# A change to a kernel

A Trainium2 kernel in Tile. Each change is traced through the code before it is run; then its result is given, and at the end why.

## The inputs

From the reference program:

~~~python
D_MODEL = 1024
BATCH = 1
SEQ = 1024
DEPTH = 1
NSA_HEADS = 8
NSA_KV_GROUPS = 2
NSA_HPG = NSA_HEADS // NSA_KV_GROUPS
NSA_HEAD_DIM = 64
N_NSA_BRANCH = 3
CMP_LEN = 32
CMP_STRIDE = 16
CMP_HIDDEN = 128
SLC_LEN = 64
SLC_TOPK = 16
WINDOW = 512
Q_BLOCK = 128
FORCE_SCORE = 1.0e4
GLA_HEADS = 4
GLA_DK = 64
GLA_DV = 128
GLA_GATE_RANK = 16
GLA_GATE_TAU = 16.0
GLA_CHUNK = 64
ROPE_THETA = 500000.0
ROPE_DIM = NSA_HEAD_DIM // 4
D_FF = (8 * D_MODEL + 3 * 256 - 1) // (3 * 256) * 256
EPS = 1e-6
NEG_INF = -1e30
NSA_Q_COLS = NSA_HEADS * NSA_HEAD_DIM
NSA_KV_COLS = N_NSA_BRANCH * 2 * NSA_KV_GROUPS * NSA_HEAD_DIM
NSA_GATE_COLS = NSA_HEADS * N_NSA_BRANCH
GLA_QK_COLS = GLA_HEADS * GLA_DK
GLA_V_COLS = GLA_HEADS * GLA_DV
MERGE_COLS = 2 * D_MODEL
IN_COLS = NSA_Q_COLS + NSA_KV_COLS + NSA_GATE_COLS + 2 * GLA_QK_COLS + 2 * GLA_V_COLS + GLA_GATE_RANK + MERGE_COLS
kernel_name = 'hybrid_nsa_gla_gated_merge_block'
_drawn_inputs = setup_inputs
def setup_inputs(seed: int = 0) -> dict:
    key = jax.random.key(seed)
    ks = jax.random.split(key, 20)
    L = DEPTH
    def nrm(k, shape, scale):
        return jax.random.normal(k, shape, jnp.float32) * scale
    flat_blk = CMP_LEN * NSA_HEAD_DIM
    return {
        'x': nrm(ks[0], (BATCH, SEQ, D_MODEL), 1.0),
        'norm_mix': 1.0 + nrm(ks[1], (L, D_MODEL), 0.02),
        'w_in': nrm(ks[2], (L, D_MODEL, IN_COLS), D_MODEL ** -0.5),
        'cmp_pe_k': nrm(ks[3], (L, CMP_LEN, NSA_HEAD_DIM), 0.1),
        'cmp_pe_v': nrm(ks[4], (L, CMP_LEN, NSA_HEAD_DIM), 0.1),
        'cmp_k_w1': nrm(ks[5], (L, flat_blk, CMP_HIDDEN), flat_blk ** -0.5),
        'cmp_k_w2': nrm(ks[6], (L, CMP_HIDDEN, NSA_HEAD_DIM), CMP_HIDDEN ** -0.5),
        'cmp_v_w1': nrm(ks[7], (L, flat_blk, CMP_HIDDEN), flat_blk ** -0.5),
        'cmp_v_w2': nrm(ks[8], (L, CMP_HIDDEN, NSA_HEAD_DIM), CMP_HIDDEN ** -0.5),
        'gla_gate_w2': nrm(ks[9], (L, GLA_GATE_RANK, GLA_QK_COLS), GLA_GATE_RANK ** -0.5),
        'gla_gate_b': nrm(ks[10], (L, GLA_QK_COLS), 0.1),
        'gla_norm': 1.0 + nrm(ks[11], (L, GLA_DV), 0.02),
        'w_up_nsa': nrm(ks[12], (L, NSA_Q_COLS, D_MODEL), NSA_Q_COLS ** -0.5),
        'w_up_gla': nrm(ks[13], (L, GLA_V_COLS, D_MODEL), GLA_V_COLS ** -0.5),
        'w_out': nrm(ks[14], (L, D_MODEL, D_MODEL), D_MODEL ** -0.5),
        'norm_ffn': 1.0 + nrm(ks[15], (L, D_MODEL), 0.02),
        'w_ffn_gate': nrm(ks[16], (L, D_MODEL, D_FF), D_MODEL ** -0.5),
        'w_ffn_up': nrm(ks[17], (L, D_MODEL, D_FF), D_MODEL ** -0.5),
        'w_ffn_down': nrm(ks[18], (L, D_FF, D_MODEL), D_FF ** -0.5),
        'norm_final': 1.0 + nrm(ks[19], (D_MODEL,), 0.02),
    }
def setup_inputs(seed=0):
    import zlib
    import numpy as np
    out = dict(_drawn_inputs(seed))
    spreads = {}
    factors = {'norm_mix': 3.578,
     'cmp_pe_k': 8.0,
     'cmp_pe_v': 20.92,
     'gla_gate_b': 3.536,
     'gla_norm': 7.603,
     'norm_ffn': 11.771,
     'norm_final': 8.021}
    for name, (base, spread) in spreads.items():
        noise = np.random.default_rng([zlib.crc32(name.encode()), seed]).standard_normal(out[name].shape)
        drawn = base * np.exp(spread * noise) if base else spread * noise
        out[name] = jnp.asarray(drawn.astype(out[name].dtype))
    for name, factor in factors.items():
        out[name] = (out[name] * factor).astype(out[name].dtype)
    return out
~~~

## The kernel

This version passes the check below. Parts that the changes do not touch are left out, as marked.

~~~python
from collections import deque
from contextlib import ExitStack
import numpy as np
import concourse.bass as bass
import concourse.tile as tile
from concourse import mybir
from concourse._compat import with_exitstack
F32 = mybir.dt.float32
F32R = mybir.dt.float32r
BF = mybir.dt.bfloat16
U8 = mybir.dt.uint8
AF = mybir.ActivationFunctionType
OP = mybir.AluOpType
AX = mybir.AxisListType.X
T, D, DFF = 1024, 1024, 2816
NK, NB, NF, NM = D // 128, T // 128, DFF // 128, D // 128
# ... lines 17 to 24 left out
NP, MH = NF // 2, NM // 2
# ... lines 26 to 58 left out
class Fill:
# ... lines 60 to 71 left out
    def cost(self):
        return sum(c for c, _ in self.q)
# ... lines 74 to 79 left out
NBIG, NMID, NSMALL = 16, 10, 8
NU, FINE = 4, 3
class Plan:
    def __init__(self, brs, fill, unit):
        self.fill, self.unit = fill, unit
        self.t, self.free = 0.0, dict(A=0.0, D=0.0, P=0.0)
# ... lines 86 to 93 left out
        for b in brs:
            if (b.g, b.i) != seen:
                seen = (b.g, b.i)
                self.prep.append((*seen, len(self.scores)))
            for fn, n in b.scores():
                self.scores.append((b, fn, n))
            b.ready = None
            ts = b.turns()
            for k, (fn, n) in enumerate(ts):
                self.turns.append((b, fn, n, k == len(ts) - 1))
# ... lines 104 to 108 left out
    def prepare(self):
        u = self.prep.popleft()[:2]
        self.unit(*u)
        t = self.on("D", self.t, 404.0)
        t = self.on("P", t, 2061.0)
        t = self.on("D", t, 808.0)
        self.known[u] = self.on("P", t, 2748.0)
# ... lines 116 to 122 left out
        held = 0 if b.br == 0 else 1
# ... lines 124 to 126 left out
    def score(self):
# ... lines 128 to 138 left out
        t = self.on("D", self.t, 65 + 1.041 * w * m)
        t = self.on("A", max(t, pf), m * (237 + 0.833 * w))
        self.s.append(t + LAT)
        self.s.sort()
        t = self.on("D", t, 150.0)
        t = max(self.on("D", t, 130 + 0.52 * w if b.br else 330.0), self.on("A", t, 187 + 0.833 * w) if b.br and n == 2 else 0.0)
# ... lines 145 to 153 left out
    def turn(self):
        b, fn, n, last = self.turns.popleft()
        later = fn()
# ... lines 157 to 159 left out
        t = self.on("D", t, 68 + 267.0 * n)
        self.tb.append(t + LAT)
        self.tb.sort()
        self.pend.append((t + LAT, later, n, b, last))
        if last and b.br:
            self.p += [self.t + LAT] * (1 if b.nkb <= PAIR else 2)
    def value_at(self):
        if not self.pend:
            return None
        t, _, _, b, _ = self.pend[0]
        return max(t, self.o) if b.br == 0 and b.j == 0 else t
    def value(self):
        _, later, n, b, last = self.pend.popleft()
        later()
        self.t += 218.0 * n if b.br else 436.0
        if last and b.br == 2 and b.j == 1:
            t = self.on("A", self.t, 478.0)
            t = self.on("D", t, 670.0)
            self.o = t + LAT
    def run(self):
        ops = dict(T=(self.turn_at, self.turn), S=(self.score_at, self.score), P=(self.value_at, self.value))
        while self.scores or self.turns or self.pend:
            at = {k: ops[k][0]() for k in ops}
            now = [k for k in ops if at[k] is not None and at[k] <= self.t]
            if now:
                ops[now[0]][1]()
                continue
            nxt = min((v, k) for k, v in at.items() if v is not None)
            if self.fill.q and self.d <= self.t and nxt[0] > self.t + WAIT:
                cost, fn = self.fill.q.popleft()
                self.t += cost
                said = fn()
                if said == "pause":
                    self.d = self.on("A", self.t, 478.0) + LAT
                elif said in ("part", "load"):
                    self.d = self.t + (LOADED if said == "load" else LOADED / 2)
                    self.on("A", self.t + 2500.0, 1040.0)
                continue
            self.t = nxt[0] if not self.fill.q or nxt[0] <= self.t + WAIT else min(nxt[0], self.d)
@with_exitstack
def layer_kernel(ctx, tc, a, outT):
    nc = tc.nc
# ... lines 202 to 211 stand in the diff
            banks["open"].close()
        banks["open"] = ExitStack()
        banks["pool"] = banks["open"].enter_context(
            tc.tile_pool(name=nm, bufs=1, space=bass.MemoryType.PSUM, reuse_waits="tile"))
        banks["tags"] = tags
    def bank(tag, n=512):
        return banks["pool"].tile([128, n], F32, name=tag, bufs=banks["tags"][tag])
    ctx.callback(lambda: banks["open"].close())
    ctx.enter_context(tc.manual_schedule(engines={mybir.EngineType.PE}))
    def ps_s():
        return bank("s", 1024)
    def ps_t():
        return bank("t")
    def ps_o():
        return bank("o")
    def ps_d():
        return bank("d")
    def ps_m():
        return bank("m")
    psum("pp1", m=2, t=4, o=1, d=1)
    def big(nm, dt=F32, shape=(1024,)):
        return sb.tile([128, *shape], dt, name=nm, tag="c", bufs=NBIG)
    def prob(nm, dt=F32, shape=(1024,)):
        return sb.tile([128, *shape], dt, name=nm, tag="p", bufs=4)
    def row(nm, dt=F32, shape=(1024,)):
        return rows.tile([128, *shape], dt, name=nm, tag="h", bufs=2 * NK)
    def mid(nm, dt=F32, shape=(512,)):
        return cur["pool"].tile([128, *shape], dt, name=nm, tag=cur["tag"], bufs=cur["bufs"])
    def small(nm, dt=F32, shape=(256,)):
        return sb.tile([128, *shape], dt, name=nm, tag="e", bufs=NSMALL)
    def tiny(nm, n, bufs=2):
        return sb.tile([128, n], F32, name=nm, bufs=bufs)
    def f(ap):
        return ap.bitcast(F32)
    def hs(hf):
        return slice(512 * hf, 512 * (hf + 1))
# ... lines 248 to 257 left out
    cmb = mcst.tile([128, NB, 64], BF, name="cmb")
    lev = mcst.tile([128, NLV, 64], U8, name="lev")
    gains = cst.tile([128, 3, NK], F32, name="gains")
    ggain = mcst.tile([128, 1], F32, name="ggain")
    eps = cst.tile([128, 1], F32, name="eps")
    w2b = mcst.tile([17, 256], F32, name="w2b")
    def load_consts():
        load(ident, a["consts"][:, CI:CI + 128])
        load(tri, a["consts"][:, CTRI:CTRI + 128])
        load(cmul, a["consts"][:, CMUL:CMUL + 64])
        load(ggain, a["gla_norm"])
        load(w2b, a["gla_w2b"])
        V.tensor_copy(identb, ident)
        t = big("cst1")
        load(t[:, :768], a["consts"][:, CMD:CMD + 768])
        V.tensor_copy(mdb, t[:, 0:128])
        V.tensor_copy(meb, t[:, 128:256])
        V.tensor_copy(cmb.rearrange("p b n -> p (b n)"), t[:, 256:768])
        t = big("cst2")
        load(t[:, :64 * NLV], a["consts"][:, CLEV:CLEV + 64 * NLV])
# ... lines 278 to 292 stand in the diff
        PE.matmul(ps, wh, xh, start=first, stop=False)
        PE.matmul(ps, wh, xl, start=False, stop=False)
        PE.matmul(ps, wl, xh, start=False, stop=last)
    def dense(jobs, two=True, per=1, ready=None):
        w, out = dict(ready or {}), []
        def load(n, o):
            if n < len(jobs) and o < jobs[n][0].shape[1] and (n, o) not in w:
                w[n, o] = half_weights(jobs[n][0], o)
        def at(n):
            def getw(k):
                wh, wl = w[n, k // 4 * 4]
                return wh[:, k % 4, :], wl[:, k % 4, :]
            return getw
        out += [(0.0, lambda: load(0, 0)), (0.0, lambda: load(0, 4))]
        for n in range(len(jobs)):
            items = jobs[n][1](at(n))
            cut = (len(items) // 2 if two else 0) + 4 * per
            out.append((0.0, lambda n=n: load(n + 1, 0)))
            out += items[:cut]
            out.append((0.0, lambda n=n: load(n + 1, 4)))
            out += items[cut:]
        return out
    def products(getw, bank, xh, xl, w0, evac, fine=False):
        st, out, n = {}, [], len(xh)
        def at(k, i):
            if k + i == 0:
                st["p"] = bank()
            wh, wl = getw(w0 + k)
            w, x = ((wh, xh[k]), (wh, xl[k]), (wl, xh[k]))[i]
            PE.matmul(st["p"], w, x, start=k + i == 0, stop=k == n - 1 and i == 2)
            if k == n - 1 and i == 2:
                evac(st["p"])
                return "pause"
        for k in range(n):
            if fine:
                out += [(216.0, lambda k=k, i=i: at(k, i)) for i in range(3)]
            else:
                out.append((648.0, lambda k=k: [at(k, i) for i in range(3)][2]))
        return out
    def rms_sums(parts, st):
        for i, blocks in enumerate(parts):
            for b, blk in enumerate(blocks):
                PE.matmul(st[:, b:b + 1], blk, ones[:, 0:1], start=i + b == 0,
                          stop=i == len(parts) - 1 and b == len(blocks) - 1)
    def rms_root(st, n, denom, r, tmp=None):
        v, q = [t[:, :n] for t in tmp or (tiny("nv", 32), tiny("nq", 32))]
        S.activation(q, st[:, :n], AF.Ln, scale=1.0 / denom, bias=eps)
        V.tensor_scalar(v, st[:, :n], -0.5 / denom, -0.5 * EPS, op0=OP.mult, op1=OP.add)
        S.activation(q, q, AF.Exp, scale=-0.5)
        V.tensor_mul(v, v, q)
        V.tensor_mul(v, v, q)
        V.scalar_tensor_tensor(r, v, 1.5, q, op0=OP.add, op1=OP.mult)
    def diagonals(r):
        n, part, out = r.shape[1], r, []
        for i in range(2):
            q = sb.tile([128, 4], F32R, name="rq", bufs=4)[:, :n]
            V.tensor_copy(q, part)
            dg = mid("dg", F32R, (4, 128))[:, :n, :]
            V.tensor_tensor(dg, ident[:, None, :].to_broadcast([128, n, 128]),
                            f(q)[:, :, None].to_broadcast([128, n, 128]), OP.mult)
            out.append(dg.rearrange("p a b -> p (a b)"))
# ... lines 354 to 363 left out
        S.activation(out, z, AF.Abs)
        S.activation(out, out, AF.Exp, scale=-1.0)
        S.activation(out, out, AF.Ln, bias=1.0)
        V.scalar_tensor_tensor(out, z, 0.0, out, op0=OP.min, op1=OP.subtract)
    V.memset(ones, 1.0)
    V.memset(eps, EPS)
    V.tensor_copy(onesr, ones)
    log_exp()
    warm = prob("warm", BF)[:, :512]
    V.memset(warm, 0.0)
    wp = ps_d()
    for i in range(9):
        PE.matmul(wp, warm[:, 0:128], warm, start=i == 0, stop=i == 8)
    hh, hl, w0 = [], [], []
    rbc = cst.tile([128, 1024], F32, name="rbc")
    rtok = mcst.tile([128, NB], F32, name="rtok")
    ssq = big("ssq")
    def load(dst, src):
        tc.keep_in_program_order(SP.dma_start(dst, src))
# ... lines 383 to 389 stand in the diff
            load(xf[:, hs(0)], a["xT"][:, k, hs(0)])
            if k == 0:
                load(gains, a["gains"])
            load(wf, a["w_s"][:, k, :])
            load(xf[:, hs(1)], a["xT"][:, k, hs(1)])
            for hf in range(2):
                x, hi = xf[:, hs(hf)], th[:, hs(hf)]
                S.activation(hi, x, AF.Copy, scale=gains[:, 0, k:k + 1])
                if hf == 0:
                    S.activation(wh, wf, AF.Copy)
                V.scalar_tensor_tensor(tl[:, hs(hf)], x, gains[:, 0, k:k + 1], f(hi), op0=OP.mult, op1=OP.subtract)
                if hf == 0:
                    (P if k > 1 else V).tensor_tensor(wl, wf, f(wh), OP.subtract)
        w0.append((wh, wl))
        if k == 0:
            S.activation(ssq, xf, AF.Square)
        else:
            S.activation(xf, xf, AF.Square)
            if k < NK - 1:
                P.tensor_add(ssq, ssq, xf)
        hh.append(th)
        hl.append(tl)
# ... lines 412 to 414 left out
    qg = [big(f"qg{i}", shape=(2, 512)) for i in range(2)]
    kg = [big(f"kg{i}", shape=(2, 512)) for i in range(2)]
    def scaled(dst, ps, hf, s=None):
        if s is None:
            V.tensor_mul(dst, ps, rbc[:, hs(hf)])
        else:
            V.scalar_tensor_tensor(dst, ps, s, rbc[:, hs(hf)], op0=OP.mult, op1=OP.mult)
    V.tensor_add(ssq, ssq, xf)
    ssh, ssl = big("ssh", F32R), big("ssl", F32R)
    for hf in range(2):
        S.activation(ssh[:, hs(hf)], ssq[:, hs(hf)], AF.Copy)
        V.tensor_tensor(ssl[:, hs(hf)], ssq[:, hs(hf)], f(ssh[:, hs(hf)]), OP.subtract)
    acc = [ps_m(), ps_m(), ps_t(), ps_t(), ps_t(), ps_t()]
    dst = [x[hf][:, i, :] for x, i in ((qg, 0), (qg, 1), (kg, 0)) for hf in range(2)]
    for k in range(NK):
        wh, wl = w0[k]
        for hf in range(2):
            if k == NK - 1 and hf == 1:
                for h, sp in enumerate((ps_o(), ps_d())):
                    PE.matmul(sp, onesr, ssh[:, hs(h)], start=True, stop=False)
                    PE.matmul(sp, onesr, ssl[:, hs(h)], start=False, stop=True)
                    rms_root(sp, 512, float(D), rbc[:, hs(h)], [mid("nv"), mid("nq")])
            for m in range(3):
                three(acc[2 * m + hf], wh[:, bs(m)], wl[:, bs(m)], hhf[hf][k], hlf[hf][k], k == 0, k == NK - 1)
    for n in range(6):
        hf = n % 2
# ... lines 441 to 445 left out
    def root_turned():
        ps = ps_o()
        for b in range(NB):
            PE.matmul(ps[:, b:b + 1], rbc[0:1, bs(b)], ones[0:1, 0:1], start=True, stop=True)
        V.tensor_copy(rtok, ps[:, :NB])
    def proj(evac, bank=ps_m, fine=False):
# ... lines 452 to 462 left out
    def token_proj(src, ncol, per, evac, after={}):
        parts = []
        for k in range(NK):
            if k % per == 0:
                wh, wl = big("th", F32R), big("tl", F32R)
            o = (k % per) * ncol
            part(src[:, k, :], wh[:, o:o + ncol], wl[:, o:o + ncol], wf=mid("wt") if ncol > NA else None)
            parts.append((wh[:, o:o + ncol], wl[:, o:o + ncol]))
        for b in range(NB):
            ps = ps_t()[:, :ncol]
            for k, (wh, wl) in enumerate(parts):
                PE.matmul(ps, hh[k][:, bs(b)], wh, start=k == 0, stop=False)
                PE.matmul(ps, hh[k][:, bs(b)], wl, start=False, stop=False)
                PE.matmul(ps, hl[k][:, bs(b)], wh, start=False, stop=k == NK - 1)
# ... lines 477 to 479 left out
    vs = [big(f"vs{i}", F32R, (2, 4, 128)) for i in range(4)]
# ... lines 481 to 488 left out
        V.scalar_tensor_tensor(lo, src, rt, f(hi), op0=OP.mult, op1=OP.subtract)
    vgd = dr.tile([NB, 128, 512], F32, name="vgd")
    def evac_b(ps, b, rt):
        t = mid("vt")
        S.activation(t, ps, AF.Copy, scale=rt)
        SP.dma_start(vgd[b], t)
    token_proj(a["w_b"], 512, 2, evac_b)
    lsg = [None] * 4
    lrT = [small("lrT") for _ in range(4)]
    for t in lrT:
        P.memset(t[0:32, :], 1.0)
# ... lines 500 to 504 left out
    def decay(p):
        z = mid("z")
        lsg[p] = mid("lsg", shape=(2, 256))
# ... lines 508 to 512 left out
    st = [[mcst.tile([128, 256], F32, name=f"st{i}{j}") for j in range(2)] for i in range(2)]
    for i in range(2):
        for j in range(2):
            P.memset(st[i][j], 0.0)
    obd = dr.tile([128, GH, T], F32, name="obd")
    ob2 = dr.tile([128, GH, T], F32, name="ob2")
    CH = {}
    XQ = [[prob("xq", shape=(4, 2, 2, 64)) for _ in range(2)] for _ in range(2)]
    for i in range(2):
        for g in range(2):
            P.memset(XQ[i][g], 0.0)
    def gla_prep(c):
# ... lines 525 to 532 left out
        d["v"] = mid("vc")
        SP.dma_start(d["v"], vgd[c])
        xx = d["x"] = [big("xx", shape=(4, 2, 128)), big("xx", shape=(4, 2, 128))]
# ... lines 536 to 538 left out
        for g, n in ((0, 4), (1, NLV - 4)):
            for i in range(4 * g, 4 * g + n):
                h = LEVELS[i]
                v = lv(cum, h)
                P.tensor_tensor(lv(xx[g][:, i - 4 * g], h), v,
# ... lines 544 to 546 left out
            for i in range(4 * g, 4 * g + n):
# ... lines 548 to 553 left out
                P.tensor_tensor(x[:, :, :, :h], x[:, :, :, :h], lv(d["k"], h)[:, :, :, :h], OP.mult)
# ... lines 555 to 564 left out
        d["at"] = mid("at", shape=(2, 2, 128))
# ... lines 566 to 574 left out
            V.tensor_mul(d["at"][:, :, o, :], ps[:, :256].rearrange("p (j t) -> p j t", j=2),
                         ident[:, None, :].to_broadcast([128, 2, 128]))
# ... lines 577 to 587 left out
    def gla_out(c):
        d = CH[c]
        po = ps_d()
        for hd in range(GH):
            j, o = hd // 2, hd % 2
            if c:
                PE.matmul(po[:, bs(hd)], st[c % 2][j][:, bs(o)], d["cum"][:, j, :], start=True, stop=False)
            PE.matmul(po[:, bs(hd)], d["v"][:, bs(hd)], d["at"][:, j, o, :], start=not c, stop=True)
        ot = mid("ot", shape=(GH, 128))
        S.activation(ot.rearrange("p h t -> p (h t)"), po, AF.Copy)
        SP.dma_start(obd[:, :, bs(c)], ot)
# ... lines 599 to 606 left out
    def gla_state(c):
# ... lines 608 to 612 left out
        for j in range(2):
            for o in range(2):
                r = slice(64 * o, 64 * o + 64)
                V.scalar_tensor_tensor(st[(c + 1) % 2][j][r, bs(o)], st[c % 2][j][r, bs(o)], d["ls"][r, j:j + 1],
                                       ps[r, 256 * j + 128 * o:256 * j + 128 * (o + 1)], op0=OP.mult, op1=OP.add)
    after = {2: [lambda: turn_rank(0)], 3: [lambda: decay(0)], 4: [lambda: turn_rank(1)],
             5: [lambda: decay(1), lambda: gla_prep(0)]}
# ... lines 620 to 622 left out
    V.tensor_scalar(gate, gate, 1.0, None, op0=OP.add)
# ... lines 624 to 653 left out
    P.memset(kc, 0.0)
    vc = [[mcst.tile([128, 128], F32R, name=f"vc{g}{o}") for o in range(2)] for g in range(NG)]
    def compress_job(kv):
        d = {}
        def evac(p, hf):
            if hf == 0:
                d["s"] = [big("kst") for _ in range(NG)]
                d["w1"] = [big("w1", shape=(8, 128)) for _ in range(2)]
                for i in range(2):
                    SP.dma_start(d["w1"][i], a["cmp_w1"][kv][:, 8 * i:8 * i + 8, :])
                d["w2"], d["pe"] = small("w2"), tiny("pe", 16)
                SP.dma_start(d["w2"][:, :128], a["cmp_w2"][kv])
                SP.dma_start(d["pe"], a["cmp_pe"][kv])
            for g in range(NG):
                r = slice(64 * g, 64 * g + 64)
                t, bc = d["s"][g], rbc[r, hs(hf)]
                V.tensor_mul(t[0:64, hs(hf)], p[r, :], bc)
                if hf == 0:
                    V.tensor_mul(t[64:128, 0:511], p[r, 1:512], rbc[r, 1:512])
                else:
                    V.tensor_mul(t[64:128, 511:1023], p[r, :], bc)
            if hf == 0:
                b = d["b"] = mid("pb")[:, :128]
# ... lines 677 to 680 left out
        def hidden(g):
            def fn():
                if g == 0:
                    d["ph"] = ps_m()
# ... lines 685 to 697 left out
        def turned():
            ps = ps_m()
# ... lines 700 to 702 left out
            P.memset(hd, 0.0)
            S.activation(hd[:, :128].rearrange("p (g n) -> p g n", g=NG)[:, :, 0:63],
                         ps[:, :128].rearrange("p (g n) -> p g n", g=NG)[:, :, 0:63], AF.Copy)
        def second():
            ps = ps_m()
# ... lines 708 to 728 left out
    def key_job(br):
        def evac(p, hf):
            if hf == 0:
                ks[br] = [big(f"ks{br}{g}", F32R) for g in range(NG)]
            rc, rs = mid("rc"), mid("rs")
            SP.dma_start(rc, a["rope"][:, 0, hs(hf)])
            SP.dma_start(rs, a["rope"][:, 1, hs(hf)])
            kt, sw = mid("krt"), mid("ksw")
# ... lines 737 to 747 left out
    zd = dr.tile([20, 128, T], F32, name="zd")
    def gate_job(j, bank=ps_m, fine=False):
        def evac(p, hf):
            t = mid("zt")
            if j < 4:
                e = mid("ze")
                V.tensor_mul(t, p, rbc[:, hs(hf)])
                log_sigmoid(e, t)
                S.activation(e, e, AF.Exp)
                P.tensor_tensor(t, t, e, OP.mult)
            else:
                S.activation(t, p, AF.Copy)
                P.tensor_tensor(t, t, rbc[:, hs(hf)], OP.mult)
            SP.dma_start(zd[j, :, hs(hf)], t)
        return a["w_t"][12 + j], proj(evac, bank, fine)
    j0, h0, t0, s0 = compress_job(0)
    j1, h1, t1, s1 = compress_job(1)
    w1, w2 = dense([j1]), dense([key_job(0)])
    fill.add(dense([j0]) + w1[:7] + h0 + w1[7:16] + t0 + w1[16:] + s0 + w2[:7] + h1 + w2[7:16] + t1 + w2[16:] + s1
# ... lines 767 to 771 left out
    qr = [[big(f"qr{g}{h}", shape=(2, 512)) for h in range(2)] for g in range(NG)]
# ... lines 773 to 775 left out
    def squares(h, hf):
        tz, sq = prob("tz", shape=(2, 512)), mid("sq")
        SP.dma_start(tz[:, 0, :], obd[:, h, hs(hf)])
        SP.dma_start(tz[:, 1, :], zd[h, :, hs(hf)])
        qh, ql = mid("qh", F32R), mid("ql", F32R)
        S.activation(sq, tz[:, 0, :], AF.Square)
        S.activation(qh, sq, AF.Copy)
        P.tensor_tensor(ql, sq, f(qh), OP.subtract)
# ... lines 784 to 786 left out
    for n, (h, hf) in enumerate(pieces):
        if n + 1 < len(pieces):
            ahead.append(squares(*pieces[n + 1]))
# ... lines 790 to 794 left out
        nv, nq = mid("nv"), mid("nq")
        rms_root(ps, 512, float(GDV), nq, [nv, nq])
        t = tz[:, 0, :]
        V.scalar_tensor_tensor(t, t, ggain, nq, op0=OP.mult, op1=OP.mult)
        V.tensor_mul(t, t, tz[:, 1, :])
        SP.dma_start(ob2[:, h, hs(hf)], t)
# ... lines 801 to 809 left out
    def unit(g, i):
# ... lines 811 to 813 left out
        SP.dma_start(rp, a["rope"][:, :, bs(i)])
# ... lines 815 to 817 left out
        P.tensor_mul(qa, qt, rp[:, 0:1, :].to_broadcast([128, 2, 128]))
        P.tensor_mul(qb, qb, rp[:, 1:2, :].to_broadcast([128, 2, 128]))
        P.tensor_add(qa, qa, qb)
        both = big("qs", F32R, (2, 2, 2, 128))
        qs = d["qs"] = [both[:, 0], both[:, 1]]
        for par in range(2):
# ... lines 824 to 826 left out
            P.tensor_tensor(qs[par][r, 1], qa[r], f(qs[par][r, 0]), OP.subtract)
            P.tensor_tensor(qs[par][o, 1], qa[r], f(qs[par][r, 0]), OP.subtract)
        d["gt"] = gate[:, i, 12 * g:12 * g + 12].rearrange("p (h b) -> p b h", b=3)
    class Branch:
# ... lines 831 to 914 left out
        def turned(self, pt, c):
            th, tl = mid("pth", F32R), mid("ptl", F32R)
# ... lines 917 to 919 left out
        def cmp_turn(self):
# ... lines 921 to 924 left out
            def later():
                d["o"] = ps_o()
                po = d["o"].rearrange("p (j h q) -> p j h q", j=2, h=2)
                for t in parts:
                    for par in range(2):
                        PE.matmul(po[:, :, par, :], vc[self.g][par], t[:, 0:256].rearrange("p (j q) -> p j q", j=2),
                                  start=t is parts[0] and par == 0, stop=False)
            return later
        def turn(self, kb, n):
# ... lines 934 to 938 left out
            def later():
                last = self.br == 2 and kb + n == self.nkb and self.j == 1
                po = d["o"][:, 256 * self.j:256 * (self.j + 1)]
                for t in parts:
                    for b in range(n):
                        k = self.k0 + kb + b
                        PE.matmul(po, vs[k // 2][:, k % 2, 2 * (self.br - 1) + self.g, :], t[:, 256 * b:256 * (b + 1)],
                                  start=False, stop=last and t is parts[1] and b == n - 1)
                if last:
                    self.finish()
            return later
        def finish(self):
# ... lines 951 to 953 left out
            if oa[g][hf] is None:
                oa[g][hf] = big("oa", shape=(2, 512))
            fo = mid("fo")
# ... lines 957 to 964 left out
    ud = dr.tile([NM, 128, T], F32, name="ud")
    obh, obl = [], []
    def up_job(m):
        def make(getw):
            def evac(p, hf):
                t = mid("zt")
                S.activation(t, p, AF.Copy)
                SP.dma_start(ud[m, :, hs(hf)], t)
# ... lines 973 to 979 left out
    def load_ob(n):
        hf = n // 2
        for h in (2 * (n % 2), 2 * (n % 2) + 1):
            if hf == 0:
                obh.append(row("obh", F32R))
                obl.append(row("obl", F32R))
            th, tl, t = obh[h][:, hs(hf)], obl[h][:, hs(hf)], row("obf", shape=(512,))
            SP.dma_start(t, ob2[:, h, hs(hf)])
            S.activation(th, t, AF.Copy)
            (V if h % 2 else P).tensor_tensor(tl, t, f(th), OP.subtract)
        if n < 3:
            return "part"
        ups = dense([up_job(m) for m in range(NM - NU, NM)], per=FINE)
        n = len(ups) - 8 * FINE
        fill.add(ups[:n] + [(0.0, lambda: early.update({(0, o): half_weights(a["w_up"][0], o) for o in (0, 4)}))] + ups[n:])
# ... lines 995 to 999 left out
    for g in range(NG):
        for j in range(2):
            th, tl = big("oah", F32R), big("oal", F32R)
# ... lines 1003 to 1005 left out
            oah.append(th)
            oal.append(tl)
    fill.flush()
    psum("pp3", m=7, o=1)
    mg = [[None] * NK for _ in range(2)]
    def merge_job(m):
        def make(getw):
            out, ps = [], {}
            for hf in range(2):
                def keep_ps(p, hf=hf):
                    ps[hf] = p
                def evac(p, hf=hf):
                    za, zb = mid("za"), mid("zb")
                    SP.dma_start(za, zd[4 + m, :, hs(hf)])
                    SP.dma_start(zb, zd[12 + m, :, hs(hf)])
                    if m >= NM - NU:
                        u = mid("u")
                        SP.dma_start(u, ud[m, :, hs(hf)])
                    S.activation(za, za, AF.Sigmoid)
                    S.activation(zb, zb, AF.Sigmoid)
                    if m >= NM - NU:
                        P.tensor_tensor(zb, u, zb, OP.mult)
                    else:
                        V.tensor_mul(zb, ps[hf], zb)
                    V.tensor_mul(za, za, p)
                    V.tensor_add(za, za, zb)
                    t = mg[hf][m] = row("mg", F32R, (2, 512))
                    S.activation(t[:, 0, :], za, AF.Copy)
                    V.tensor_tensor(t[:, 1, :], za, f(t[:, 0, :]), OP.subtract)
                if m < NM - NU:
                    out += products(getw, ps_m, [t[:, hs(hf)] for t in obh], [t[:, hs(hf)] for t in obl], 4, keep_ps)
                out += products(getw, ps_m, [t[:, hs(hf)] for t in oah], [t[:, hs(hf)] for t in oal], 0, evac)
            return out
        return a["w_up"][m][:, 0:4 if m >= NM - NU else 8, :], make
    fill.add(dense([merge_job(m) for m in range(NM)], ready=early))
    fill.flush()
# ... lines 1042 to 1054 stand in the diff
                S.activation(sq, xv, AF.Square)
                if m == 0:
                    sacc[hf] = sq
                else:
                    V.tensor_add(sacc[hf], sacc[hf], sq)
            return products(getw, ps_m, [t[:, 0, :] for t in mg[hf]],
                            [t[:, 1, :] for t in mg[hf]], 0, evac)
        return a["w_out"][m], make
    def split(src, th, tl, eng):
        S.activation(th, src, AF.Copy)
        eng.tensor_tensor(tl, src, f(th), OP.subtract)
    def total(st, sq, r):
# ... lines 1067 to 1082 stand in the diff
    fill.add(dense([out_job(0, m) for m in range(NM)], False))
    fill.flush()
    work = dense([out_job(1, m) for m in range(NM)], False)
    fill.add(work[:11] + [(900.0, lambda: total(ps_o(), [sacc[0]], rbc[:, hs(0)])), (0.0, first_blocks)] + work[11:])
# ... lines 1087 to 1114 stand in the diff
            self.w, self.ps, self.s = {}, {}, {}
        def load(self):
# ... lines 1117 to 1123 stand in the diff
            if nm not in r:
                x, y = dict(S1=("21", "22"), S2=("S1", "11"), S3=("11", "21"), S4=("12", "S2"))[nm]
                x, y = self.sums(x), self.sums(y)
                t = r[nm] = fa.tile([128, 512], F32, name="ws", tag="ws", bufs=4)
                V.tensor_tensor(t, x, y, OP.add if nm == "S1" else OP.subtract)
# ... lines 1129 to 1136 stand in the diff
            wh, wl = self.w.pop(nm)
            if first:
                self.ps[bank] = ps_m()
            for k in range(MH):
                xh, xl = XB[x, k][:, 0, :], XB[x, k][:, 1, :]
                ps, c = self.ps[bank], slice(128 * k, 128 * k + 128)
                PE.matmul(ps, wh[:, c], xh, start=first and k == 0, stop=False, skip_group_check=not first)
                PE.matmul(ps, wh[:, c], xl, start=False, stop=False, skip_group_check=not first)
                PE.matmul(ps, wl[:, c], xh, start=False, stop=k == MH - 1, skip_group_check=not first)
        def copy(self, nm, bank):
            t = self.s[nm] = mid("sc")
            S.activation(t, self.ps[bank], AF.Copy)
        def after(self, what):
            s, ps = self.s, self.ps
            if what.startswith("="):
                self.done(self.p, what[1:], None, ps.pop(what[1:]))
            elif what.startswith("copy"):
                self.copy(what[4], what[5])
            if what == "11":
                V.tensor_add(s["1"], ps.pop("B"), s["1"])
                self.done(self.p, "11", s.pop("1"), None)
            elif what == "copy3A":
                P.tensor_tensor(s["3"], s["3"], s.pop("5"), OP.add)
# ... lines 1160 to 1165 left out
    SEVEN = (("11", "11", "A", True, "copy1A"), ("12", "21", "B", True, "11"), ("S2", "T2", "A", False, "copy2A"),
             ("S1", "T1", "C", True, "copy5C"), ("S3", "T3", "A", False, "copy3A"), ("S4", "22", "C", False, "12"),
             ("22", "T4", "A", False, "21"))
# ... lines 1169 to 1171 left out
    actd = [[dr.tile([128, 512], F32, name="actd") for _ in range(7)] for _ in range(NP)]
    G, U = {}, {}
    def gated(p, blk, t, ps):
        if t is None:
            t = mid("g")
        S.activation(t, t if ps is None else ps, AF.Silu)
        G[p, blk] = t
    def raised(p, blk, t, ps):
        g = G.pop((p, blk))
        if t is None:
            t = g
        V.tensor_mul(t, g, t if ps is None else ps)
        U[blk] = t
        d = actd[p]
        if blk == "11":
            SP.dma_start(d[0], t)
        elif blk == "22":
            SP.dma_start(d[5], t)
        elif blk == "12":
            t1, t2 = mid("t1"), mid("t2")
            V.tensor_sub(t1, t, U.pop("11"))
            SP.dma_start(d[3], t1)
            V.tensor_sub(t2, U["22"], t1)
            SP.dma_start(d[2], t2)
            P.tensor_tensor(t, U.pop("22"), t, OP.subtract)
            SP.dma_start(d[4], t)
            U["T2"] = t2
        else:
            SP.dma_start(d[1], t)
            t4 = mid("t4")
            P.tensor_tensor(t4, t, U.pop("T2"), OP.subtract)
            SP.dma_start(d[6], t4)
    pairs = []
    for p in range(NP):
        pairs += [Pair(a["w_gate"], p, gated), Pair(a["w_upf"], p, raised)]
    todo = [(pairs[0], s) for s in EIGHT[:4]] + [(pairs[1], s) for s in SEVEN[:2]] + [(pairs[0], s) for s in EIGHT[4:]]
    todo += [(pairs[1], s) for s in SEVEN[2:]] + [(q, s) for q in pairs[2:] for s in SEVEN]
    loads = deque(pairs)
    for _ in range(2):
        loads.popleft().load()
    def prepare(i):
        if i < len(todo):
            q, s = todo[i]
            if s is SEVEN[0] and loads:
                loads.popleft().load()
            q.prep(s)
    prepare(0)
    prepare(1)
    for i, (q, s) in enumerate(todo):
        prepare(i + 2)
        q.product(*s)
        if i < len(todo) - 1:
            q.after(s[4])
        if i == 0:
# ... lines 1226 to 1236 stand in the diff
    sums = [[], []]
    def plus(blk, mp, ps):
# ... lines 1239 to 1245 stand in the diff
        else:
            sums[n].append(sq)
    def store(blk, mp, hf, eng):
        m = mp + (MH if blk[0] == "2" else 0)
        xv = x1[blk, mp]
        if eng is V:
            V.scalar_tensor_tensor(xv, xv, gains[:, 2, m:m + 1], rbc[:, hs(hf)], op0=OP.mult, op1=OP.mult)
        else:
            S.activation(xv, xv, AF.Copy, scale=gains[:, 2, m:m + 1])
            P.tensor_tensor(xv, xv, rbc[:, hs(hf)], OP.mult)
        SP.dma_start(outT[:, m, hs(hf)], xv)
    def load_wd(nm, p):
        if (nm, p) not in wd:
            t = wd[nm, p] = fb.tile([128, 512], F32, name="wd", tag="wd" + nm, bufs=NP)
            SP.dma_start(t, a["w_down"][p][int(nm[1]) - 1][int(nm[0]) - 1])
        return wd[nm, p]
    def load_x1(blk):
        for mp in range(MH):
            t = x1[blk, mp] = mid("x1")
# ... lines 1265 to 1274 stand in the diff
            if n == 2:
                V.tensor_sub(s2, t, s2)
                return s2
        else:
# ... lines 1279 to 1289 stand in the diff
    BANK = "ABABABA"
# ... lines 1291 to 1296 stand in the diff
        q.after(s[4])
        psum("pp4", m=8)
        log_exp()
        for i, (n, p) in enumerate(todo):
            if p == 0:
                if n in (0, 1, 3):
                    ps[BANK[n]] = [ps_m() for _ in range(MH)]
                if n in (0, 1, 2, 6):
                    load_x1(("11", "12", "22", 0, 0, 0, "21")[n])
            if i + 3 < len(todo):
                ready.append(operands(*todo[i + 3]))
# ... lines 1308 to 1316 stand in the diff
                PE.matmul(dst, wh[:, c], xh, start=first and p == 0, stop=False, skip_group_check=not first)
                PE.matmul(dst, wh[:, c], xl, start=False, stop=False, skip_group_check=not first)
                PE.matmul(dst, wl[:, c], xh, start=False, stop=p == NP - 1, skip_group_check=not first)
                if p == NP - 1:
                    plus(OUT[n], mp, dst)
                    if n in (1, 4, 5, 6):
                        square(OUT[n], mp, int(OUT[n][1]) - 1)
        total(ps_m(), sums[0], rbc[:, hs(0)])
        for mp in range(MH):
            store("11", mp, 0, P)
# ... lines 1327 to 1332 stand in the diff
    cuts = np.cumsum([0, 512, 768, 24, 256, 256, 512, 16, 512, 2048])
    q, kv, gn, qg, kg, vg, lr, r, gm = [w[:, cuts[i]:cuts[i + 1]] for i in range(9)]
    kvb = [kv[:, 128 * i:128 * (i + 1)] for i in range(6)]
    def ktile(m, c=128):
        k, n = m.shape
        return np.ascontiguousarray(m.reshape(k // 128, 128, n // c, c).transpose(2, 1, 0, 3))
    def cols(v):
        return np.ascontiguousarray(v.reshape(NK, 128).T)
    o = {}
    o["xT"] = np.ascontiguousarray(g["x"][0].T.reshape(NK, 128, T).transpose(1, 0, 2))
    o["gains"] = np.ascontiguousarray(np.stack(
        [cols(g["norm_mix"][0]), cols(g["norm_ffn"][0]), cols(g["norm_final"])], 1))
    o["gla_norm"] = np.ascontiguousarray(g["gla_norm"][0][:, None])
    o["w_t"] = ktile(np.concatenate([qg, kg, kvb[0], kvb[1], kvb[2], kvb[4], q, r, gm], 1))
    o["w_s"] = ktile(np.concatenate([qg, kg[:, :128]], 1), 384)[0]
    o["w_a"] = ktile(np.concatenate([kvb[3], kvb[5], gn, lr], 1), NA)[0]
    o["w_b"] = ktile(vg, 512)[0]
    o["gla_w2b"] = np.concatenate([g["gla_gate_w2"][0], g["gla_gate_b"][0][None, :]], 0)
    o["cmp_w1"] = np.stack([g[k][0].reshape(16, 128, 128).transpose(1, 0, 2) for k in ("cmp_k_w1", "cmp_v_w1")])
    o["cmp_w2"] = np.stack([np.concatenate([g[k][0]] * 2, 1) for k in ("cmp_k_w2", "cmp_v_w2")])
# ... lines 1353 to 1357 left out
    o["w_down"] = np.ascontiguousarray(g["w_ffn_down"][0].reshape(NP, 2, 128, 2, 512).transpose(0, 1, 3, 2, 4))
# ... lines 1359 to 1361 left out
def kernel(**inputs):
# ... lines 1363 to 1373 left out
    return np.ascontiguousarray(y.transpose(2, 1, 0).reshape(1, T, D))
~~~

## The check

Each version is built for the chip and then run in the instruction-level simulator with its race detector on. The run must end, and the outputs must be finite and agree with the reference within bounds. A version can fail by a data race, a semaphore race, a deadlock, NaN or inf, wrong values, a read of memory that it has not written, or a refusal by the build. The simulator fills memory that was never written with NaN and refuses most reads of bytes that still belong to an earlier tile. Tile gives a tile its slot at its first write; tiles of one tag take their slots in the order in which the code first writes them, while other ready work may be reordered; a deadlock over slots is found when the kernel is built.

## Change 1, to the kernel above

~~~diff
--- before.py
+++ after.py
@@ -202,10 +202,11 @@
     V, S, P, PE, SP = nc.vector, nc.scalar, nc.gpsimd, nc.tensor, nc.sync
     cst = ctx.enter_context(tc.tile_pool(name="cst", bufs=1))
     dr = ctx.enter_context(tc.tile_pool(name="dr", bufs=1, space=bass.MemoryType.DRAM))
+    wpool = tc.alloc_tile_pool(name="wp", bufs=1)
     mcst = tc.alloc_tile_pool(name="mcst", bufs=1)
     sb = tc.alloc_tile_pool(name="sb", bufs=1)
     rows = tc.alloc_tile_pool(name="rows", bufs=1, side="right")
-    cur = dict(pool=sb, tag="b", bufs=NMID, raw=("wf", 2))
+    cur = dict(pool=sb, tag="b", bufs=NMID)
     banks = {}
     def psum(nm, **tags):
         if "open" in banks:
@@ -278,15 +279,14 @@
         V.tensor_copy(lev.rearrange("p b n -> p (b n)"), t[:, :64 * NLV])
     def part(src, wh, wl, eng=None, wf=None):
         n = src.shape[1]
-        tag, bufs = cur["raw"]
-        wf = (cur["pool"].tile([128, 512], F32, name="wf", tag=tag, bufs=bufs) if wf is None else wf)[:, :n]
+        wf = (wpool.tile([128, 512], F32, name="wf", bufs=2) if wf is None else wf)[:, :n]
         SP.dma_start(wf, src)
         S.activation(wh, wf, AF.Copy)
         (eng or V).tensor_tensor(wl, wf, f(wh), OP.subtract)
     def half_weights(src, o):
         n = min(4, src.shape[1] - o)
-        wh = cur["pool"].tile([128, 4, 128], F32R, name="wh", bufs=3)
-        wl = cur["pool"].tile([128, 4, 128], F32R, name="wl", bufs=3)
+        wh = wpool.tile([128, 4, 128], F32R, name="wh", bufs=3)
+        wl = wpool.tile([128, 4, 128], F32R, name="wl", bufs=3)
         part(*[t.rearrange("p a b -> p (a b)") for t in (src[:, o:o + n, :], wh[:, :n, :], wl[:, :n, :])], eng=P)
         return wh, wl
     def three(ps, wh, wl, xh, xl, first, last):
@@ -383,7 +383,7 @@
     for k in range(NK):
         if k % 2 == 0:
             wh2, wl2 = big("w0h", F32R, (2, 512)), big("w0l", F32R, (2, 512))
-        xf, wf = big("xf"), sb.tile([128, 512], F32, name="wf", bufs=2)[:, :384]
+        xf, wf = big("xf"), wpool.tile([128, 512], F32, name="wf", bufs=2)[:, :384]
         th, tl = row("hh", F32R), row("hl", F32R)
         wh, wl = wh2[:, k % 2, :384], wl2[:, k % 2, :384]
         with tc.high_priority():
@@ -1042,13 +1042,14 @@
     sb.release()
     mcst.release()
     fa = tc.alloc_tile_pool(name="fa", bufs=1, reuse_waits="tile")
-    cur.update(pool=fa, tag="t", bufs=20, raw=("wr", 10))
+    cur.update(pool=fa, tag="t", bufs=15)
     x1d = [[dr.tile([128, 512], F32, name="x1d") for _ in range(NM)] for _ in range(2)]
     sacc = [None, None]
     def out_job(hf, m):
         def make(getw):
             def evac(p):
-                xv, sq = mid("xr"), mid("sq")
+                xv = fa.tile([128, 512], F32, name="xr", bufs=3)
+                sq = mid("sacc") if m == 0 else fa.tile([128, 512], F32, name="sq", bufs=2)
                 SP.dma_start(xv, a["xT"][:, m, hs(hf)])
                 V.tensor_add(xv, p, xv)
                 SP.dma_start(x1d[hf][m], xv)
@@ -1067,16 +1068,17 @@
         for i, t in enumerate(sq):
             PE.matmul(st, ones, t, start=i == 0, stop=i == len(sq) - 1)
         rms_root(st, 512, float(D), r, [mid("nv"), mid("nq")])
-    XB, raw1 = {}, []
+    XB = {}
+    xnd = [[dr.tile([128, 512], F32, name="xnd") for _ in range(NM)] for _ in range(2)]
     def normed(hf, m):
         t = mid("xn")
         SP.dma_start(t, x1d[hf][m])
         V.scalar_tensor_tensor(t, t, gains[:, 1, m:m + 1], rbc[:, hs(hf)], op0=OP.mult, op1=OP.mult)
+        SP.dma_start(xnd[hf][m], t)
         return t
     def first_blocks():
         for m in range(NM):
             t = normed(0, m)
-            raw1.append(t)
             b = XB["11" if m < MH else "21", m % MH] = fa.tile([128, 2, 512], F32R, name="xb", tag="xb", bufs=8)
             split(t, b[:, 0, :], b[:, 1, :], V)
     log_exp()
@@ -1087,28 +1089,31 @@
     fill.flush()
     rows.release()
     fr = tc.alloc_tile_pool(name="fr", bufs=1, side="right", reuse_waits="tile")
-    later = []
     def block(nm, j, t, eng, tag=None):
         b = XB[nm, j] = fr.tile([128, 2, 512], F32R, name="xt", tag="x" + (tag or nm), bufs=MH)
         split(t, b[:, 0, :], b[:, 1, :], eng)
     def second_blocks():
-        for j in range(MH):
-            b12 = normed(1, j)
-            block("12", j, b12, V, "T4")
-            later.append([j, b12])
-        for j in range(MH):
-            b22 = normed(1, MH + j)
-            block("22", j, b22, P if j % 2 else V)
-            later[j].append(b22)
-    def sums_of_blocks(j, b12, b22):
-        t1, t2 = mid("t1"), mid("t2")
-        V.tensor_sub(t1, b12, raw1[j])
-        V.tensor_sub(t2, b22, t1)
-        block("T2", j, t2, V)
-        block("T1", j, t1, P)
-        V.tensor_sub(b22, b22, b12)
-        block("T3", j, b22, P)
-        V.tensor_sub(raw1[MH + j], raw1[MH + j], t2)
+        for m in range(NM):
+            if m < MH:
+                block("12", m, normed(1, m), V, "T4")
+            else:
+                block("22", m - MH, normed(1, m), P if m % 2 else V)
+    def again(hf, m):
+        t = mid("xa")
+        SP.dma_start(t, xnd[hf][m])
+        return t
+    def sums_of_blocks(j):
+        b11, b12, b22 = again(0, j), again(1, j), again(1, MH + j)
+        V.tensor_sub(b11, b12, b11)
+        V.tensor_sub(b12, b22, b12)
+        V.tensor_sub(b22, b22, b11)
+        block("T2", j, b22, V)
+        block("T1", j, b11, P)
+        block("T3", j, b12, P)
+        b21 = again(0, MH + j)
+        V.tensor_sub(b21, b21, b22)
+        last.append(b21)
+    last = []
     class Pair:
         def __init__(self, src, p, done):
             self.src, self.p, self.done = src, p, done
@@ -1117,7 +1122,7 @@
             self.raw = {}
             for i in range(2):
                 for o in range(2):
-                    t = self.raw[f"{i + 1}{o + 1}"] = fa.tile([128, 512], F32, name="wr", tag="wr", bufs=10)
+                    t = self.raw[f"{i + 1}{o + 1}"] = fa.tile([128, 512], F32, name="wr", tag="wr", bufs=8)
                     SP.dma_start(t, self.src[2 * self.p + i][:, 4 * o:4 * o + 4, :].rearrange("p a b -> p (a b)"))
         def sums(self, nm):
             r = self.raw
@@ -1129,8 +1134,8 @@
             return r[nm]
         def prep(self, step):
             t = self.sums(step[0])
-            wh = fa.tile([128, 512], F32R, name="wh", bufs=3)
-            wl = fa.tile([128, 512], F32R, name="wl", bufs=3)
+            wh = wpool.tile([128, 512], F32R, name="wh", bufs=3)
+            wl = wpool.tile([128, 512], F32R, name="wl", bufs=3)
             split(t, wh, wl, P)
             self.w = dict(self.w, **{step[0]: (wh, wl)})
         def product(self, nm, x, bank, first, after):
@@ -1226,11 +1231,11 @@
             total(ps_o(), [sacc[1]], rbc[:, hs(1)])
             second_blocks()
         if i == 3:
-            for x in later:
-                sums_of_blocks(*x)
+            for j in range(MH):
+                sums_of_blocks(j)
         if i == 9:
             for j in range(MH):
-                block("T4", j, raw1[MH + j], P)
+                block("T4", j, last[j], P)
     fr.release()
     fb = tc.alloc_tile_pool(name="fb", bufs=1, side="right", reuse_waits="tile")
     x1, wd = {}, {}
@@ -1239,7 +1244,7 @@
         xv = x1[blk, mp]
         V.tensor_add(xv, xv, ps)
     def square(blk, mp, n):
-        sq = fa.tile([128, 512], F32, name="sq", tag="wr", bufs=10) if sums[n] else mid("sq")
+        sq = fa.tile([128, 512], F32, name="sq", tag="wr", bufs=8) if sums[n] else mid("sq")
         S.activation(sq, x1[blk, mp], AF.Square)
         if sums[n]:
             V.tensor_add(sums[n][0], sums[n][0], sq)
@@ -1265,10 +1270,14 @@
             m, hf = mp + (MH if blk[0] == "2" else 0), int(blk[1]) - 1
             SP.dma_start(t, x1d[hf][m])
     def weight(n, p):
+        if n == 0 and p < 3:
+            t = fa.tile([128, 512], F32, name="wr", tag="wr", bufs=8)
+            SP.dma_start(t, a["w_down"][p][0][0])
+            return t
         w = {nm: load_wd(nm, p) for nm in (("11",), ("12",), ("21", "22"), ("21", "22"), ("22",), ("12",), ("22",))[n]}
         if n in (0, 1, 6):
             return w[("11", "12", 0, 0, 0, 0, "22")[n]]
-        s2 = wd["11", p]
+        s2 = load_wd("11", p)
         t = fa.tile([128, 512], F32, name="ws", tag="ws", bufs=4)
         if n in (2, 3):
             V.tensor_add(t, w["21"], w["22"])
@@ -1279,11 +1288,11 @@
             V.tensor_sub(t, w["22" if n == 4 else "12"], s2)
         return t
     def operands(n, p):
-        ar = fa.tile([128, 512], F32, name="ar", tag="wr", bufs=10)
+        ar = fa.tile([128, 512], F32, name="ar", tag="wr", bufs=8)
         SP.dma_start(ar, actd[p][n])
         x = fa.tile([128, 2, 512], F32R, name="xb", tag="xb", bufs=8)
-        wh = fa.tile([128, 512], F32R, name="wh", bufs=3)
-        wl = fa.tile([128, 512], F32R, name="wl", bufs=3)
+        wh = wpool.tile([128, 512], F32R, name="wh", bufs=3)
+        wl = wpool.tile([128, 512], F32R, name="wl", bufs=3)
         split(weight(n, p), wh, wl, P)
         split(ar, x[:, 0, :], x[:, 1, :], V)
         return wh, wl, x[:, 0, :], x[:, 1, :]
@@ -1291,6 +1300,7 @@
     OUT = ("11", "11", "12", "22", "22", "12", "21")
     todo = [(n, p) for n in range(7) for p in range(NP)]
     ready, ps = deque(), {}
+    late = [(blk, mp) for mp in range(MH) for blk in ("22", "12")]
     with tc.manual_schedule(engines={mybir.EngineType.SP}):
         for i in range(3):
             ready.append(operands(*todo[i]))
@@ -1308,9 +1318,10 @@
             wh, wl, xh, xl = ready.popleft()
             if n == 6 and p == 3:
                 total(ps_m(), sums[1], rbc[:, hs(1)])
-                for mp in range(MH):
-                    store("22", mp, 1, P)
-                    store("12", mp, 1, V)
+            if n == 6 and p >= 5:
+                for blk, mp in late[:2 if p < 7 else 1]:
+                    store(blk, mp, 1, P if blk == "22" and mp < 3 else V)
+                late = late[2 if p < 7 else 1:]
             first = n in (0, 1, 3)
             for mp in range(MH):
                 dst, c = ps[BANK[n]][mp], bs(mp)
@@ -1327,6 +1338,7 @@
             store("21", mp, 0, V)
     fa.release()
     fb.release()
+    wpool.release()
 def layout(inp):
     g = {k: np.asarray(v) for k, v in inp.items()}
     w = g["w_in"][0]
~~~

### Trace

1. Diff in order.
- `wpool` opens before `mcst`; `cur` loses `raw`.
- `part` takes `wf` (2 bufs), and `half_weights` takes `wh`/`wl` (3 each), from `wpool`. The opening loop's `wf` does too.
- `fa`: tag "t" goes from 20 to 15 buffers. New tags are `xr` (3) and `sq` (2), with `sacc` in "t".
- `raw1` goes. DRAM `xnd` is added, written in `normed` and read in `again`.
- `second_blocks` and `sums_of_blocks` are rewritten, and the list `last` is new.
- Tag "wr" goes from 10 to 8; `prep` and `operands` use `wpool`.
- `weight` loads three early tiles in "wr"; `s2` goes through `load_wd`.
- The "22" and "12" stores move from `n == 6, p == 3` to `p >= 5`.
- `wpool.release()` comes at the end.

2. Is the pool order legal? The left side is `cst`, `wpool`, `mcst`, `sb`. `sb` and `mcst` are released, then `fa` opens above `wpool`. At the end `fa.release()` precedes `wpool.release()`, and `fb` is on the right. The nesting holds.

3. Space, in 2 KiB buffers.
- `wpool` has 2+3+3 = 8, or 16 KiB, which were in `sb` before.
- `fa` before: t 20, wr 10, wh/wl 6, xb 8×2 = 16, ws 4, a sum of 56, or 112 KiB.
- `fa` after: t 15, wr 8, xr 3, sq 2, xb 16, ws 4, a sum of 48, or 96 KiB. With `wpool` that makes 112 KiB.
The two sums are equal, so the later phases grow by nothing.

4. Weights in `wpool`. `half_weights` writes [128,4,128] F32R and `prep` writes [128,512] F32R, both 2048 bytes per partition under the names `wh` and `wl`. Each tile is split and then read by the product that pops it. `prepare(i + 2)` runs before product i, so three pairs are live: i, i+1, i+2. That is exactly 3. In the last phase the queue holds three pairs, and `operands(*todo[i + 3])` asks for a fourth before `ready.popleft()` of pair i. Does that block? The fourth waits for the readers of pair i-1, whose matmuls are already issued: at trip i the ready queue holds i, i+1, i+2, and i+3 needs the slot of pair i, whose matmuls come later in code order. PE does not wait on pair i+3 to run pair i, and the splitting engines only delay, unless something PE needs at trip i sits behind them. The old code had the same three buffers and the same order in `fa`, and this hunk adds no edge between pair i's matmuls and pair i+3's split.

5. Out projection. `xr` is written by the DMA, added to, stored to `x1d` and squared. For m = 0, `sq` is a "t" tile kept in `sacc[hf]`; for m > 0 it lives until the add. Three `xr` and two `sq` rotate with no long-lived holder. `V.tensor_add(xv, p, xv)` has one PSUM input, which is legal for VectorE.

6. `xnd`. `normed` writes `xnd[hf][m]` after its scalar_tensor_tensor, and `again` reads it at i == 3. Both halves are written by then: half 0 in `first_blocks`, half 1 in `second_blocks` at i == 0. Tile draws the DRAM dependency as it does for tiles of `dr` in general. In `block`, `split` only reads t.

7. Sums for one j. b11 becomes 12-11 = T1. b12 becomes 22-12 = T3. b22 becomes 22-T1 = T2. b21 becomes 21-T2 = T4. The old code gave the same four. "T2", "T1" and "T3" receive b22, b11 and b12, which match. `last` has four entries before i == 9 reads them.

8. Tag "t" in this middle phase. `last` holds 4, and each j adds three transient tiles. G holds up to 4 blocks, and U and `sc` hold a few more. No count forced past 15 shows in the printed lines; the EIGHT tuple is left out, so the exact peak stays open.

9. Early weights. At n = 0, p < 3, `weight` loads `a["w_down"][p][0][0]`, the same source that `load_wd("11", p)` computes. `wd["11", p]` is then absent, and the new `s2 = load_wd("11", p)` creates it at its first later use. No read precedes a write.

10. Tag "t" in the down phase. The names drawn from `mid` are `x1`, the first `sq` of each half, and `nv`/`nq`. `load_x1` makes MH = 4 tiles per call.
- n = 0: "11", 4 live.
- n = 1: "12", 8 live. At p = 10, `square("11", ...)` finds `sums[0]` empty, so one `mid("sq")` is taken: 9.
- n = 2: "22", 13 live.
- n = 4, p = 10: `square("22", ...)` finds `sums[1]` empty: 14.
- n = 6, p = 0: `load_x1("21")` asks for 4: 18 wanted.
The tag has 15.

11. Can any of the 14 be free by then? "11" is read by `store("11", mp, 0, P)` after the whole loop. `sums[0][0]` is read by the final `total`. "12" and "22" are read by their stores, now at n = 6, p >= 5. `sums[1][0]` is read by `total(ps_m(), sums[1], ...)` at n = 6, p = 3. None has its last reader before n = 6, p = 0. The second to fourth tiles of "21" therefore have no slot.

12. Could the later stores run first and free slots? They need `rbc[:, hs(1)]` from that `total`, whose `rms_root` writes `mid("nv")` and `mid("nq")`. These are tag "t" tiles first written after the "21" tiles in code order, so they queue behind tiles that cannot get a slot. The "21" loads are also SP DMAs inside `manual_schedule` for SP, so SP stops at the second of them. Behind it on SP stand the `actd` and weight loads for n = 6, p = 3 onward, and the output DMAs of the stores. Three operand sets are already loaded, so PE stops after a few trips. The cycle is: x1 "21" tile 1 waits for a slot; the slot waits for a store; the store waits for `nv`/`nq` and for SP; both stand behind tile 1.

13. Cross-check against the passing version. It had 20 buffers: 16 x1 + 2 sums + `nv` + `nq` = 20, exactly enough. The five buffers moved to `xr` and `sq` serve only `out_job`; `load_x1` still calls `mid`. No printed line changes `cur` after the `fa` setup. Sixteen x1 tiles alone already exceed 15.

14. The late list. Its eight entries go as 2, 2, 1, 1, 1, 1 over p = 5..10, so all are stored. That part is complete, but it only pushes the releases later.

15. Weighing. The arithmetic, `xnd` ordering, pool nesting and total space hold. The shortage in tag "t" is certain on every schedule, because tiles of one tag take slots in code order. The forecast is a deadlock over slots, found when the kernel is built, at the second "21" x1 tile in the down projection.

Verdict before the run: it deadlocks (chance of passing: 4 in 100).

### Result

The version deadlocked.

~~~text
DeadlockException: Deadlock detected!
Tile wh_15617 (needed by I-15619, InstActivation from kernel.py::1065) is waiting for a slot of tag 'wh' (without tag= or offset=, a tile's tag is its name) of pool 'wp' (bufs=3); all of that tag's slots are held by wh_15554, wh_15575, wh_15596.
Tile x1_15547 (needed by I-15548, InstDMACopy from kernel.py::1271) is waiting for a slot of tag 't' of pool 'fa' (bufs=15); all of that tag's slots are held by sq_14423, x1_13880, x1_13882, x1_13884, x1_13886, x1_14149, x1_14151, x1_14153, x1_14155, x1_14446, x1_14448, x1_14450, x1_14452, x1_15543, x1_15545.
If the tiles on a line above must be live at the same time, raise bufs= for their tag or give some of them another tag.
  line 1382, in kernel: with tile.TileContext(nc, schedule_with_timeline_sim=True) as tc:
~~~

## Trying a fix

Steps 10 to 13 found this fault. Tag 't' (bufs=15) holds 12 x1 tiles, sq_14423 and "21" tiles x1_15543 and x1_15545; x1_15547 finds none. The second sum's slot was already free, so the third tile blocks, and wh_15617 waits behind SP. The idle xr and sq buffers can carry "21".

~~~diff
--- before.py
+++ after.py
@@ -1267,5 +1267,10 @@
     def load_x1(blk):
         for mp in range(MH):
-            t = x1[blk, mp] = mid("x1")
+            if blk == "21":
+                tag, bufs = ("xr", 3) if mp < 3 else ("sq", 2)
+                t = fa.tile([128, 512], F32, name="x1", tag=tag, bufs=bufs)
+            else:
+                t = mid("x1")
+            x1[blk, mp] = t
             m, hf = mp + (MH if blk[0] == "2" else 0), int(blk[1]) - 1
             SP.dma_start(t, x1d[hf][m])
~~~

The four "21" tiles take three xr slots and one sq slot, idle since the out projection. Tag "t" then peaks at 12 x1 tiles plus two sums, 14. At n == 6, p == 3 the total's matmul releases the second sum, so 13 plus nv and nq makes exactly 15. No pool grows. The exact fit, and the late stores in SP's fixed order, which the deadlock kept from being tried, are the remaining risks. Chance of passing: 86 in 100.

The patched version passed the check.

The run confirms the count: with the four "21" tiles in `xr` and `sq`, tag `t` suffices, and the late stores in SP's order end. The patch cures the shortage and gives up nothing of the change, though `t` has no slack; the patched version was not run on a chip. "Tag "t" then peaks at 12 x1 tiles plus two sums, 14" is false: `nv` and `nq` bring the peak to 15, as the forecast's next sentence adds.

## Why change 1 failed

A tag must have a slot for every tile whose last use can run only after the next tile's first write, for example because it depends on that write, or because it or something it needs stands behind it in an engine's order or in the tag's slot order. A tile whose last use can run without that write, as half 1's `sq` here, only delays the next tile. The rule follows from the given slot order and the deadlock message. Before the change, `bufs=20` covered all sixteen `x1` tiles, the sums and the `total` temporaries, so no `x1` load on SP waited for a slot that only work behind it could free.

On a chip. The build stops while the instructions are being ordered, so no program exists and nothing reaches a chip.

The trace in hindsight. The forecast was right. Steps 10 to 12 decided it: 14 live tiles, four more wanted, SP in order.

False: step 11, "The second to fourth tiles of "21" therefore have no slot", and step 12, "SP stops at the second of them", with step 15's "at the second "21" x1 tile". The second got one once trip 3's `total` matmuls had read half 1's `sq`; the third blocks. In step 12's cycle, "tile 1", counted from 0, should likewise be tile 2. Step 12, "the `actd` and weight loads for n = 6": `load_wd("22", p)` is cached from n = 2, so only `ar` loads wait there. Step 13, "= 20, exactly enough": half 1's `sq` is read before `nv` and `nq` are written, so 19 would do in the down projection.

Step 8 rested on a left-out tuple; the patched version, also with 15 buffers, shows that 15 are enough there, though not the exact peak. Step 4's `wh` doubt closes too: that wait is a consequence. Its sentence "The fourth waits for the readers of pair i-1" is false: with three buffers, pair i+3 takes the slot of pair i, as the same step says next.

To carry over. When a tag's `bufs` is cut because some names moved out, recount the tag in every later phase that still draws from it, and also when the last reader is moved later. Under a manually ordered DMA queue, follow what stands behind the first load without a slot.
